# A change to a kernel

A Trainium2 kernel in raw Bass. Each change is traced through the code before it is run; then its result is given, and at the end why.

## The inputs

From the reference program:

~~~python
D_MODEL = 1024
BATCH = 1
SEQ = 512
DEPTH = 2
DEC_BATCH = 8
DEC_SEQ = 16
PAST_LEN = 256
CHUNK = 64
MIX_WIDTH = D_MODEL
RET_WIDTH = MIX_WIDTH // 2
CONV_WIDTH = MIX_WIDTH - RET_WIDTH
N_RET_HEADS = 4
RET_HEAD_DIM = RET_WIDTH // N_RET_HEADS
CONV_K = 3
D_FF = 4 * D_MODEL
ROPE_BASE = 10000.0
RMS_EPS = 1e-6
GN_EPS = 1e-5
IN_COLS = 4 * RET_WIDTH + 3 * CONV_WIDTH
SPLITS = [RET_WIDTH, 2 * RET_WIDTH, 3 * RET_WIDTH, 4 * RET_WIDTH,
          4 * RET_WIDTH + CONV_WIDTH, 4 * RET_WIDTH + 2 * CONV_WIDTH]
kernel_name = "hymba_retention_shortconv_stream_step"
_drawn_inputs = setup_inputs
def setup_inputs(seed: int = 0) -> dict:
    key = jax.random.key(seed)
    ks = jax.random.split(key, 13)
    f32 = jnp.float32
    nrm = jax.random.normal
    return {
        "x_prompt": nrm(ks[0], (BATCH, SEQ, D_MODEL), f32),
        "x_sample": nrm(ks[1], (DEC_BATCH, DEC_SEQ, D_MODEL), f32),
        "state_ret": 0.1 * nrm(ks[2], (DEPTH, DEC_BATCH, N_RET_HEADS, RET_HEAD_DIM, RET_HEAD_DIM), f32),
        "state_conv": nrm(ks[3], (DEPTH, DEC_BATCH, CONV_K - 1, CONV_WIDTH), f32),
        "ln1_w": 1.0 + 0.02 * nrm(ks[4], (DEPTH, D_MODEL), f32),
        "w_in": nrm(ks[5], (DEPTH, D_MODEL, IN_COLS), f32) * D_MODEL ** -0.5,
        "conv_w": nrm(ks[6], (DEPTH, CONV_WIDTH, CONV_K), f32) * CONV_K ** -0.5,
        "ret_norm_w": 1.0 + 0.02 * nrm(ks[7], (DEPTH, RET_WIDTH), f32),
        "w_out": nrm(ks[8], (DEPTH, MIX_WIDTH, D_MODEL), f32) * MIX_WIDTH ** -0.5,
        "ln2_w": 1.0 + 0.02 * nrm(ks[9], (DEPTH, D_MODEL), f32),
        "w_mlp_up": nrm(ks[10], (DEPTH, D_MODEL, D_FF), f32) * D_MODEL ** -0.5,
        "w_mlp_down": nrm(ks[11], (DEPTH, D_FF, D_MODEL), f32) * D_FF ** -0.5,
        "ln_f_w": 1.0 + 0.02 * nrm(ks[12], (D_MODEL,), f32),
    }
def setup_inputs(seed=0):
    import zlib
    import numpy as np
    out = dict(_drawn_inputs(seed))
    spreads = {}
    factors = {'ret_norm_w': 5.777, 'ln_f_w': 8.339, 'ln2_w': 3.457}
    for name, (base, spread) in spreads.items():
        noise = np.random.default_rng([zlib.crc32(name.encode()), seed]).standard_normal(out[name].shape)
        drawn = base * np.exp(spread * noise) if base else spread * noise
        out[name] = __import__('jax').numpy.asarray(drawn.astype(out[name].dtype))
    for name, factor in factors.items():
        out[name] = (out[name] * factor).astype(out[name].dtype)
    return out
~~~

## The kernel

This version passes the check below. Parts that the changes do not touch are left out, as marked.

~~~python
import math
import numpy as np
import concourse.bass as bass
from concourse import mybir
from contextlib import ExitStack
DEPTH, D, TOK, SEQ, NB, NS = 2, 1024, 640, 512, 8, 16
P = 128
NT = TOK // P
SAMPLE = NT - 1
KT = D // P
H, HD, RW, CW = 4, 128, 512, 512
FT = CW // P
HALF = TOK // 2
NBLK = 4 * D // 1024
# ... lines 15 to 18 left out
ORDER = [SAMPLE, 0, 1, 2, 3]
# ... lines 20 to 65 left out
B11, B21, SUM_1112, SUM_111222, SUM_1222, B22, SUM_ALL = range(PRODUCTS)
SAMPLE_PARTS = [1, 0, 2]
SAMPLE_PART = {B11: 0, B21: 1, SUM_1222: 0, B22: 2}
QUADS = 2 * NBLK + 2
# ... lines 70 to 85 left out
def mlp_steps():
    out = []
    for b in range(OUT, NBLK):
        for i in range(PRODUCTS):
            out += [("up", b, i, h) for h in range(2)]
        for i in range(PRODUCTS):
            if i in (SUM_1222, B22):
                out.append(("down sample", b, i))
            out += [("down", b, i, h, pair) for h in range(2) for pair in range(2)]
            if i in (B11, B21):
                out.append(("down sample", b, i))
# ... lines 97 to 99 left out
def half_used(item, h):
# ... lines 101 to 104 left out
    return STEP["down sample", b, i] if i in (B11, B21) else STEP["down", b, i, h, 1]
X_ADDS = ([(B11, p) for p in range(2)] + [(B21, "sample")]
          + [(i, p) for i in (B21, SUM_1112, SUM_111222, SUM_1222) for p in range(2)] + [(B22, "sample")]
          + [(i, p) for i in (B22, SUM_ALL) for p in range(2)])
def x_adds_to(b, i, which):
    return (b + 1) * len(X_ADDS) + X_ADDS.index((i, which)) + 1
# ... lines 111 to 121 left out
def program(nc, x_p, x_s, state_ret, state_conv, norm_rows, ln2_w, w_in, conv_w, ret_w, w_out, w_up, w_down,
# ... lines 123 to 127 left out
    with ctx:
        KB = 1024
        at = [(nc.sbuf_base + 31) // 32 * 32]
# ... lines 131 to 140 left out
        x_wide = place("x", [P, NT, D + 2], f32)
        x, x_eps = x_wide[:, :, 0:D], x_wide[:, :, 0:D + 1]
        def x_left(t):
            first = t * (D + 2)
            return x_wide[:].rearrange("p t c -> p (t c)")[:, first - 1:first + D // 2]
# ... lines 146 to 167 left out
        squares_out = place("squares_out", [P, 2, D + 2], f32, inner_at)
# ... lines 169 to 188 left out
        xn_wide = place("xn", [P, 2, D + 2], f32, temp_at)
        xn = xn_wide[:, :, 0:D]
# ... lines 191 to 205 left out
        squares_2 = place("squares_2", [P, 2, D + 2], f32, norm_at + 20 * KB)
# ... lines 207 to 225 left out
        norm_row = place("norm_row", [P, D], f32)
# ... lines 227 to 231 left out
        right_sums = place("right_sums", [P, 2], f32)
        y_right = place("y_right", [P, 2, D // 2], f32, norm_at)
# ... lines 234 to 238 left out
        minus_half, plus_half = halves_of[:, 0:H], halves_of[:, H:]
# ... lines 240 to 303 left out
            def at(self, layer, n):
                assert not isinstance(n, int) or n + self.start > 0
                return layer * self.per_layer + (n + self.start)
# ... lines 307 to 312 left out
        norm_row_in = Signal("norm_row_in", 32)
# ... lines 314 to 320 left out
        step_done = Signal("step_done", len(STEPS), start=1)
# ... lines 322 to 336 left out
        product_copied = Signal("product_copied", (NBLK + 1) * len(COPIES))
        hidden_summed = Signal("hidden_summed", (NBLK + 1) * len(C_SUMS))
        hidden_mixed = Signal("hidden_mixed", 2 * (NBLK + 1))
        last_relu = Signal("last_relu", 2 * NBLK)
        quarter_relu = Signal("quarter_relu", 3 * NBLK)
        hidden_ready = Signal("hidden_ready", 5 * NBLK)
        mid_hi = Signal("mid_hi", 3 * (NBLK + 1))
        mid_lo = Signal("mid_lo", 3 * (NBLK + 1))
        mid_diff = Signal("mid_diff", NBLK + 1)
        a_diff = Signal("a_diff", len(DIFFS) * (NBLK + 1))
        a_hi = Signal("a_hi", PRODUCTS * (NBLK + 1))
        a_lo = Signal("a_lo", PRODUCTS * (NBLK + 1))
        x_added = Signal("x_added", (NBLK + 1) * len(X_ADDS), start=1)
# ... lines 350 to 383 left out
        right_root = ctx.enter_context(nc.semaphore("right_root"))
        tile_weighted = ctx.enter_context(nc.semaphore("tile_weighted"))
        tile_scaled = ctx.enter_context(nc.semaphore("tile_scaled"))
        right_squares = ctx.enter_context(nc.semaphore("right_squares"))
        right_weighted = ctx.enter_context(nc.semaphore("right_weighted"))
# ... lines 389 to 403 left out
        def settle(eng):
            eng.sem_inc(waits_passed, 1)
        @block.sync
        def _(sp):
# ... lines 408 to 411 left out
            def refill(layer, quad, products):
                for i in products:
                    sp.wait_ge(half_lo.sem, half_lo.at(layer, 2 * ((quad - 1) * PRODUCTS + i) + 2))
                    settle(sp)
                    load_quarter(layer, quad, {B21: "11", SUM_1222: "12", B22: "21", SUM_ALL: "22"}[i])
            def load_unit(layer, chunk, half, src, index):
                if chunk is not None:
                    sp.wait_ge(w_lo_ready.sem, w_lo_ready.at(layer, made(chunk - 1, half)))
                    settle(sp)
# ... lines 421 to 423 left out
            def load_norm_row(table, index):
                sp.dma_start(norm_row[:], table[bass.ds(index, 1), :].to_broadcast([P, D])).then_inc(
                    norm_row_in.sem, 16)
# ... lines 427 to 435 left out
            sp.dma_start(norm_row[:], norm_rows[0:1, :].to_broadcast([P, D])).then_inc(norm_row_in.sem, 16)
# ... lines 437 to 445 left out
            for layer in range(DEPTH):
# ... lines 447 to 450 left out
                settle(sp)
# ... lines 452 to 467 left out
                settle(sp)
# ... lines 469 to 480 left out
                settle(sp)
# ... lines 482 to 484 left out
                settle(sp)
# ... lines 486 to 496 left out
                sp.wait_ge(step_done.sem, step_done.at(layer, STEP["up", NBLK - 1, SUM_ALL, 1] + 1))
                settle(sp)
                if layer < DEPTH - 1:
                    next_layer = nc.s_assert_within(
                        layer + 1, 0, DEPTH - 1,
                        skip_runtime_bounds_check_because="the branch is taken for layer < DEPTH - 1 only")
# ... lines 503 to 505 left out
                settle(sp)
                for i in range(2):
                    sp.wait_ge(state_out[i].sem, state_out[i].at(layer, 32))
                    settle(sp)
            for p in range(NT):
# ... lines 511 to 513 left out
                else:
                    sp.wait_ge(xn_ready.sem, xn_ready.at(DEPTH, p + (p < 2)))
# ... lines 516 to 518 left out
                else:
                    sp.dma_start(dst[:, 0:D // 2], x[:, t, 0:D // 2]).then_inc(y_out, 16)
                if p == 3:
                    sp.wait_ge(right_scaled, 1)
                    sp.dma_start(dst[:, D // 2:], y_right[:, 0]).then_inc(y_out, 16)
            sp.wait_ge(y_out, 16 * (NT + 2))
        @block.tensor
        def _(pe):
# ... lines 527 to 556 left out
            def turn(layer, what):
# ... lines 558 to 579 left out
                if kind == "past":
                    pe.wait_ge(past_in.sem, past_in.at(layer, 16))
                    settle(pe)
# ... lines 583 to 640 left out
            for layer in range(DEPTH):
# ... lines 642 to 712 left out
                def wait_banks(b, i, h):
# ... lines 714 to 722 left out
                    elif i == B11:
                        pe.wait_ge(x_added.sem, x_added.at(layer, x_adds_to(b - 1, B22, ("sample", 1)[h])))
                    elif i == B21:
                        pe.wait_ge(x_added.sem, x_added.at(layer, x_adds_to(b - 1, (SUM_ALL, B21)[h], 1)))
# ... lines 727 to 779 left out
                def down(b):
                    for i in range(PRODUCTS):
                        if i == SUM_1222:
                            pe.wait_ge(x_added.sem, x_added.at(layer, x_adds_to(b, B21, "sample")))
                        if i in (SUM_1222, B22):
                            down_sample(b, i)
                        for h in range(2):
                            for pair in range(2):
                                if h == 0:
# ... lines 789 to 803 left out
                                    else:
                                        read = {SUM_111222: B11, SUM_1222: SUM_111222, B22: SUM_1112,
                                                SUM_ALL: SUM_1222}[i]
                                        pe.wait_ge(x_added.sem, x_added.at(layer, x_adds_to(b, read, pair)))
# ... lines 808 to 810 left out
                                if b == NBLK - 1 and i == SUM_ALL and (h, pair) == (0, 0):
                                    pe.wait_ge(x_added.sem, x_added.at(layer, x_adds_to(b, B21, 1)))
                                    if layer < DEPTH - 1:
# ... lines 814 to 847 left out
                for b in range(NBLK):
# ... lines 849 to 851 left out
        def _(act):
# ... lines 853 to 864 left out
            def square(layer, base, p, tile):
# ... lines 866 to 869 left out
                nc.scalar.activation((squares_2 if base else xn_wide)[:, p % 2, 0:D + 1], x_eps[:, tile], ACT.Square,
                                     scale=MEAN, accum_out=sums[:, p:p + 1]).then_inc(squares.sem, 1)
# ... lines 872 to 912 left out
            def square1(layer, p):
                act.wait_ge(x_in[ORDER[p]], 16)
                act.wait_ge(x_added.sem, x_added.at(layer, 0))
# ... lines 916 to 936 left out
            for layer in range(DEPTH):
# ... lines 938 to 952 left out
                    act.wait_ge(small_done.sem, small_done.at(layer, SMALL["S", 0] + 1))
# ... lines 954 to 1081 left out
                def out_square(p):
                    done = [(B22, "sample"), (B22, 0), (B22, 1), (SUM_ALL, 0), (SUM_ALL, 1)][p]
                    act.wait_ge(x_added.sem, x_added.at(layer, x_adds_to(OUT, *done)))
                    square(layer, NT, p, ORDER[p])
                def square_hidden(b, hh, of, scale):
# ... lines 1087 to 1089 left out
                    nc.scalar.activation(hh, hh, ACT.Square).then_inc(hidden_ready.sem, 1)
                def last_half(b, h):
# ... lines 1092 to 1095 left out
                    nc.scalar.activation(hh, hh, ACT.Square).then_inc(hidden_ready.sem, 1)
                def mid_hi_of(b, n):
# ... lines 1098 to 1103 left out
                    if b != OUT:
                        product = {0: SUM_1222, 1: B21, 2: B22}[n]
                        act.wait_ge(step_done.sem, step_done.at(layer, STEP["down sample", b - 1, product] + 1))
# ... lines 1107 to 1166 left out
                        square_hidden(b, up11, B21, 1.0)
                        copy_product(b, SUM_111222, 1)
                        in_diff_hi_of(3)
                        weight_half(item + 5, 0)
                    else:
                        weight_half(item + 1, 1)
                        weight_half(item + 2, 0)
                        copy_product(b, B11, 0)
                        weight_half(item + 2, 1)
                        copy_product(b, B11, 1)
                        weight_half(item + 3, 0)
                        weight_half(item + 3, 1)
                        square_hidden(b, up11, B21, 1.0)
                        copy_product(b, SUM_1112, 0)
                        weight_half(item + 4, 0)
                        copy_product(b, SUM_1112, 1)
                        weight_half(item + 4, 1)
                        copy_product(b, SUM_111222, 0)
                        weight_half(item + 5, 0)
                        copy_product(b, SUM_111222, 1)
                    weight_half(item + 5, 1)
                    a_item_hi(b, B11)
                    weight_half(item + 6, 0)
                    weight_half(item + 6, 1)
                    weight_half(item + 7, 0)
                    square_hidden(b, up22, SUM_1222, -1.0)
                    weight_half(item + 7, 1)
                    square_hidden(b, up12, B22, -1.0)
                    last_half(b, 0)
                    a_item_hi(b, B21)
                    weight_half(item + 8, 0)
                def down(b):
                    item = down_item(b, 0)
                    if b != OUT:
                        last_half(b, 1)
                        mid_hi_of(b, 1)
                        mid_hi_of(b, 0)
                    weight_half(item + 1, 1)
                    a_item_hi(b, SUM_1112)
                    weight_half(item + 2, 0)
                    weight_half(item + 2, 1)
                    a_item_hi(b, SUM_111222)
                    mid_hi_of(b, 2)
                    weight_half(item + 3, 0)
                    weight_half(item + 3, 1)
                    weight_half(item + 4, 0)
                    weight_half(item + 4, 1)
                    a_item_hi(b, SUM_1222)
                    weight_half(item + 5, 0)
                    weight_half(item + 5, 1)
                    a_item_hi(b, B22)
                    weight_half(item + 6, 0)
                    weight_half(item + 6, 1)
                    a_item_hi(b, SUM_ALL)
                    if b == OUT:
                        out_square(0)
                        weight_half(item + 7, 0)
                        out_square(1)
                        out_square(2)
                        for p in range(3):
                            read_tile(p)
                        weight_half(item + 7, 1)
                    elif b < NBLK - 1:
                        weight_half(item + 7, 0)
                        weight_half(item + 7, 1)
                        weight_half(item + 8, 0)
                a_item_hi(OUT, B11)
                weight_half(PRODUCTS, 0)
                first_tap(2)
                weight_half(PRODUCTS, 1)
                first_tap(3)
                read_turn(layer, ("tail",))
                a_item_hi(OUT, B21)
                weight_half(PRODUCTS + 1, 0)
                mid_hi_of(OUT, 1)
                mid_hi_of(OUT, 0)
                down(OUT)
                for b in range(NBLK):
                    up(b)
                    down(b)
# ... lines 1247 to 1252 stand in the diff
                    for c in range(2):
                        read_turn(layer + 1, ("n1", 0, c))
                    act.wait_ge(x_added.sem, x_added.at(layer, x_adds_to(NBLK - 1, B22, 1)))
                    square(layer + 1, 0, 2, ORDER[2])
                    act.wait_ge(half_lo.sem, half_lo.at(layer, 2 * ITEMS))
                    split_first(layer + 1, 1)
                    for c in range(2):
                        read_turn(layer + 1, ("n1", 1, c))
            act.wait_ge(x_added.sem, x_added.at(DEPTH - 1, x_adds_to(NBLK - 1, B22, 1)))
# ... lines 1262 to 1271 stand in the diff
            xx = x[:, ORDER[2]]
            nc.scalar.activation(xx, xx, ACT.Copy, scale=rstd[:, 2:3]).then_inc(tile_scaled, 1)
            act.wait_ge(tile_scaled, 1)
            for p in (3, 4):
                act.wait_ge(x_added.sem, x_added.at(DEPTH - 1, x_adds_to(NBLK - 1, SUM_ALL, p - 3)))
                act.wait_ge(right_root, p - 2)
                nc.scalar.activation(squares_out[:, 0, 0:D // 2 + 1] if p == 3 else squares_out[:, 1, 0:D // 2 + 1], x_left(ORDER[p]),
                                     ACT.Square, scale=MEAN, accum_out=sums[:, p:p + 1]).then_inc(squares.sem, 1)
            for p in (3, 4):
                act.wait_ge(rstd_ready.sem, rstd_ready.at(DEPTH, p + 1))
                act.wait_ge(right_weighted, p - 2)
                nc.scalar.activation(y_right[:, p - 3], y_right[:, p - 3], ACT.Copy, scale=rstd[:, p:p + 1]
                                     ).then_inc(right_scaled, 1)
            t = ORDER[4]
            act.wait_ge(right_scaled, 2)
            act.dma_start(y_p[0, t * P:(t + 1) * P, D // 2:], y_right[:, 1]).then_inc(y_out, 16)
        @block.gpsimd
        def _(pool):
            nc.gpsimd.memset(minus_half, -0.5).then_inc(half_ready, 1)
            nc.gpsimd.memset(plus_half, 0.5).then_inc(half_ready, 1)
            nc.gpsimd.memset(x_wide[:, :, D:D + 1], math.sqrt(D * LN_EPS)).then_inc(half_ready, 1)
            pool.wait_ge(half_ready, 3)
            eps_n, turn_of = [0], [0]
            def rstd_of(out, tmp, src, scale, eps, done):
                settle(pool)
                nc.gpsimd.tensor_scalar(tmp, src, scale, eps, ALU.mult, ALU.add).then_inc(eps_step.sem, 1)
                eps_n[0] += 1
                pool.wait_ge(eps_step.sem, eps_step.at(turn_of[0], eps_n[0]))
                nc.gpsimd.tensor_tensor(out, tmp, minus_half[:, 0:tmp.shape[1]], ALU.pow).then_inc(done.sem, 1)
            def row_rstd(layer, base, p):
                pool.wait_ge(squares.sem, squares.at(layer, base + p + 1))
                settle(pool)
                nc.gpsimd.tensor_tensor(rstd[:, p:p + 1], sums[:, p:p + 1], minus_half[:, 0:1], ALU.pow
                                        ).then_inc(rstd_ready.sem, 1)
            def rotate(layer, stage, p, dst, done):
                pool.wait_ge(vector_read.sem, vector_read.at(layer, MIX_VECTOR.index(GROUP[stage, p]) + 1))
                a = dst.rearrange("p (h c f) -> p h c f", h=H, c=2)
                b = rope_tmp[:].rearrange("p (h c f) -> p h c f", h=H, c=2)
                nc.gpsimd.tensor_tensor(a[:, :, 0], a[:, :, 0], b[:, :, 1], ALU.subtract)
                nc.gpsimd.tensor_tensor(a[:, :, 1], a[:, :, 1], b[:, :, 0], ALU.add).then_inc(done.sem, 1)
            def decay_k(layer, p):
                if p == 0:
                    pool.wait_ge(consts_in, 16)
                pool.wait_ge(turned.sem, turned.at(layer, TURN["k", p] + 1))
                kk = k_rot[:, ORDER[p]].rearrange("p (h f) -> p h f", h=H)
                nc.gpsimd.tensor_tensor(kk, kk, k_decay[:, int(p == 0)].unsqueeze(2).to_broadcast([P, H, HD]),
                                        ALU.mult).then_inc(k_decayed.sem, 1)
            def spread_q(layer, h):
                pool.wait_ge(turn_read.sem, turn_read.at(layer, TURN["q", 0] + 1))
                if h == 0:
                    pool.wait_ge(spread_zero.sem, spread_zero.at(layer, 1))
                else:
                    pool.wait_ge(small_done.sem, small_done.at(layer, SMALL["so", h - 1] + 1))
                settle(pool)
                ins = nc.gpsimd.tensor_copy(diagonal_blocks(q_spread), sample_cols(qT_s[:, h]))
                ins.then_inc(q_spread_ready.sem, 1)
            def spread_v(layer, h):
                if h >= 1:
                    pool.wait_ge(small_done.sem, small_done.at(layer, SMALL["sb", h - 1] + 1))
                vv = v[:, SAMPLE, h * HD:(h + 1) * HD]
                nc.gpsimd.tensor_tensor(v_spread[:], vv.unsqueeze(1).to_broadcast([P, NB, HD]),
                                        stream_of.unsqueeze(2).to_broadcast([P, NB, HD]), ALU.mult
                                        ).then_inc(v_spread_ready.sem, 1)
            def diagonal_blocks(t):
                a = t[:].rearrange("p b t -> p (b t)")
                a = a[:, 0:NB * (P + NS)] if NB * (P + NS) <= NB * P else a
                return bass.AP(tensor=a.tensor, offset=a.offset, ap=[list(a.ap[0]), [P + NS, NB], [1, NS]])
            def finish_o(layer, p):
                pool.wait_ge(o_normed.sem, o_normed.at(layer, STAT[p] + 1))
                if STAT[p] == 0:
                    pool.wait_ge(layer_rows_in.sem, layer_rows_in.at(layer, 32))
                oo = o[:, ORDER[p]]
                nc.gpsimd.tensor_tensor(oo, oo, ret_row[:], ALU.mult).then_inc(o_scaled.sem, 1)
            def group_norm(layer, p):
                pool.wait_ge(group_stats.sem, group_stats.at(layer, STAT[p] + 1))
                rstd_of(group_rstd[:], group_var[:], group_mv[:, :, 1], 1.0, GN_EPS, group_rstd_ready)
# ... lines 1348 to 1353 stand in the diff
                eps_n[0], turn_of[0] = 0, layer
                pool.wait_ge(step_done.sem, step_done.at(layer, 0))
                settle(pool)
                nc.gpsimd.memset(q_spread[:], 0.0).then_inc(spread_zero.sem, 1)
                for p in range(NT):
                    if 2 < p + 2 < NT:
                        row_rstd(layer, 0, p + 2)
                    rotate(layer, "K", p, k_rot[:, ORDER[p]], k_rotated)
                for p in range(NT):
                    decay_k(layer, p)
                pool.wait_ge(scalar_read.sem, scalar_read.at(layer, 1))
                spread_v(layer, 0)
                for p in range(NT):
                    if p == 2:
                        spread_q(layer, 0)
                    if p == 4:
                        serve_streams(layer, 1)
                    rotate(layer, "Q", p, q_rot[:, p % 2], q_rotated)
                serve_streams(layer, 2)
                group_norm(layer, 1)
                finish_o(layer, 1)
                serve_streams(layer, 3)
                for p in (2, 3, 0, 4):
                    group_norm(layer, p)
                    finish_o(layer, p)
                def add_onto(quad, onto, name, done):
                    settle(pool)
                    pool.dma_start(raws[:, slot_of(quad, onto)], quad_weights(layer, quad, name),
                                   accum_op=ALU.add).then_inc(done.sem, 16)
                def add_half(h):
                    quad, i = BY_DMA
                    pool.wait_ge(half_lo.sem, half_lo.at(layer, 2 * (quad * PRODUCTS + B11) + h + 1))
                    settle(pool)
                    pool.dma_start(raw_half(quad, "11", h), quad_weights(layer, quad, "12")[:, :, h * 256:(h + 1) * 256],
                                   accum_op=ALU.add).then_inc(first_summed[h].sem, 16)
                for quad in range(QUADS):
                    if quad == BY_DMA[0]:
                        slot = slot_of(quad, "12")
                        pool.wait_ge(slot_in[slot].sem, slot_in[slot].at(layer, 16 * (quad + 1)))
                    else:
                        pool.wait_ge(weights_summed.sem, weights_summed.at(layer, sums_to(quad, SUM_1112, 1)))
                    add_onto(quad, "12", "22", onto_12)
                    pool.wait_ge(half_lo.sem, half_lo.at(layer, 2 * (quad * PRODUCTS + SUM_111222) + 2))
                    add_onto(quad, "11", "21", onto_11)
                    if quad == 1:
                        for t in range(3):
                            row_rstd(layer, NT, t)
                        add_half(0)
                        for t in range(3, NT):
                            row_rstd(layer, NT, t)
# ... lines 1404 to 1415 stand in the diff
        def _(dve):
            dve.sem_inc(vector_read.sem, 1)
            dve.sem_inc(x_added.sem, 1)
            f = lambda t: t.bitcast(f32)
            def split_unit(layer, chunk, half, part=None):
                ks = slice(0, 4) if part is None else slice(2 * part, 2 * part + 2)
                if part != 1:
                    dve.wait_ge(w_hi_ready.sem, w_hi_ready.at(layer, made(chunk, half)))
                ins = nc.vector.tensor_tensor(w_of(chunk, half, 1)[:, ks], w_raw[:, half, ks], f(w_of(chunk, half, 0)[:, ks]),
                                              ALU.subtract)
                if part != 0:
                    ins.then_inc(w_lo_ready.sem, 1)
            def split_first(layer, half, pieces=range(PIECES)):
                for k in pieces:
                    dve.wait_ge(w_hi_ready.sem, w_hi_ready.at(layer, made(0, half, k)))
                    nc.vector.tensor_tensor(w_of(0, half, 1)[:, k], w_raw[:, half, k], f(w_of(0, half, 0)[:, k]),
                                            ALU.subtract).then_inc(w_lo_ready.sem, 1)
            def split_chunk(layer, chunk):
                for half in range(2):
                    split_unit(layer, chunk, half)
            def normalise(layer, base, p, tile, row_count):
                dve.wait_ge(rstd_ready.sem, rstd_ready.at(layer, base + p + 1))
                dve.wait_ge(norm_row_in.sem, norm_row_in.at(layer, row_count))
                nc.vector.scalar_tensor_tensor(out=xn[:, p % 2], in0=x[:, tile], scalar=rstd[:, p:p + 1],
                                               in1=norm_row[:], op0=ALU.mult, op1=ALU.mult).then_inc(xn_ready.sem, 1)
            def normalise_last(p, width=D):
                dve.wait_ge(rstd_ready.sem, rstd_ready.at(DEPTH, p + 1))
                dve.wait_ge(norm_row_in.sem, norm_row_in.at(DEPTH, 16))
                xx = x[:, ORDER[p], 0:width]
                nc.vector.scalar_tensor_tensor(out=xx, in0=xx, scalar=rstd[:, p:p + 1], in1=norm_row[:, 0:width],
                                               op0=ALU.mult, op1=ALU.mult).then_inc(xn_ready.sem, 1)
            def weigh_tile():
                dve.wait_ge(norm_row_in.sem, norm_row_in.at(DEPTH, 16))
                dve.wait_ge(squares.sem, squares.at(DEPTH, 3))
                xx = x[:, ORDER[2]]
                nc.vector.tensor_tensor(xx, xx, norm_row[:], ALU.mult).then_inc(tile_weighted, 1)
            def weigh_right(p):
                nc.vector.tensor_tensor(y_right[:, p - 3], x[:, ORDER[p], D // 2:], norm_row[:, D // 2:], ALU.mult
                                        ).then_inc(right_weighted, 1)
            def read_n2_lo(tile, c, src):
                for half, cols, of in n2_parts(tile):
                    if half and c == 0:
                        continue
                    hi, lo = mlp_in[SUM_ALL if half else (B11, B21)[c]]
                    ins = nc.vector.tensor_tensor(lo[:, :, cols], src[:, :, of], f(hi[:, :, cols]), ALU.subtract)
                    if half:
                        ins = nc.vector.tensor_tensor(t_diff[:, :, cols], t21[:, :, cols], src[:, :, of], ALU.subtract)
                ins.then_inc(turn_lo.sem, 1)
            def read_turn_lo(layer, what):
                n = TURN[what]
                src = turned_in(what)[:].rearrange("p (k t) -> p k t", k=4)
                if what[0] == "n2":
                    dve.wait_ge(turn_read.sem, turn_read.at(layer, n + 1))
                    read_n2_lo(ORDER[what[1]], what[2], src)
                    return
                p, c = what[1:]
                ks, tile = slice(4 * c, 4 * c + 4), ORDER[p]
                hi, lo = norm_hi, norm_lo
                cols = norm_cols(tile)
                dve.wait_ge(turn_read.sem, turn_read.at(layer, n + 1))
                nc.vector.tensor_tensor(lo[:, ks, cols], src, f(hi[:, ks, cols]), ALU.subtract
                                        ).then_inc(turn_lo.sem, 1)
            def wait_group(layer, n):
                dve.wait_ge(group_done.sem, group_done.at(layer, n + 1))
            def rope(layer, stage, p, dst, done):
                n = GROUP[stage, p]
                src = mix_bank[n % 3][:].rearrange("p (h f) -> p h f", f=HD // 2)
                wait_group(layer, n)
                if (stage, p) == ("K", 0):
                    dve.wait_ge(consts_in, 16)
                if stage == "Q" and p >= 2:
                    dve.wait_ge(turned.sem, turned.at(layer, TURN["q", p - 2] + 1))
                tab = [cos_sin[:, ORDER[p], c].unsqueeze(1).to_broadcast([P, 2 * H, HD // 2]) for c in range(2)]
                nc.vector.tensor_tensor(dst.rearrange("p (h f) -> p h f", f=HD // 2), src, tab[0], ALU.mult)
                if (stage, p) != ("K", 0):
                    prev = done.at(layer, p) if p else k_rotated.at(layer, NT)
                    dve.wait_ge((done if p else k_rotated).sem, prev)
                nc.vector.tensor_tensor(rope_tmp[:].rearrange("p (h f) -> p h f", f=HD // 2), src, tab[1], ALU.mult
                                        ).then_inc(vector_read.sem, 1)
            def stats(layer, p):
# ... lines 1496 to 1504 left out
                settle(dve)
# ... lines 1506 to 1558 left out
            def add_to_x(layer, b, i, which):
                if which == "sample":
                    dve.wait_ge(step_done.sem, step_done.at(layer, STEP["down sample", b, i] + 1))
# ... lines 1562 to 1570 left out
                nc.vector.tensor_tensor(xx, xx, src[:], op).then_inc(x_added.sem, 1)
            normalise(0, 0, 0, ORDER[0], 16)
# ... lines 1573 to 1576 left out
            normalise(0, 0, 1, ORDER[1], 16)
# ... lines 1578 to 1580 left out
            normalise(0, 0, 2, ORDER[2], 16)
            for layer in range(DEPTH):
                for p in range(NT):
# ... lines 1584 to 1586 left out
                    if 2 < p + 2 < NT:
                        normalise(layer, 0, p + 2, ORDER[p + 2], 16)
# ... lines 1589 to 1824 left out
                def up(b):
# ... lines 1826 to 1828 left out
                    if b == 0:
                        weight_half(item, 1)
                        normalise(layer, NT, 3, ORDER[3], 32)
                        weight_half(item + 1, 0)
                        normalise(layer, NT, 4, ORDER[4], 32)
# ... lines 1834 to 1857 left out
                        weight_sum(q, SUM_111222, 1)
                        hidden_sum(b, B21, 0)
                        weight_half(item + 3, 0)
                        hidden_sum(b, B21, 1)
                        weight_half(item + 3, 1)
                        weight_half(item + 4, 0)
                        weight_half(item + 4, 1)
                    hidden_mix(b, 0)
                    if b == 0:
                        in_diff_lo_of(3)
                    weight_half(item + 5, 0)
                    hidden_mix(b, 1)
                    weight_half(item + 5, 1)
                    a_item_lo(b, B11)
                    hidden_sum(b, SUM_1222, 0)
                    weight_half(item + 6, 0)
                    hidden_sum(b, SUM_1222, 1)
                    weight_half(item + 6, 1)
                    hidden_sum(b, B22, 0)
                    hidden_sum(b, B22, 1)
                    weight_half(item + 7, 0)
                    weight_sum(q + 1, SUM_1112, 0)
                    weight_half(item + 7, 1)
                    weight_sum(q + 1, SUM_1112, 1)
                    a_item_lo(b, B21)
                    weight_half(item + 8, 0)
                def down(b):
                    q, item = 2 * b + 3, down_item(b, 0)
                    if b != OUT:
                        sample_lo(b, 1)
                        sample_lo(b, 0)
                    a_difference(b, SUM_1112)
                    weight_half(item + 1, 1)
                    sample_difference(b)
                    a_difference(b, SUM_1222)
                    for p in range(2):
                        add_to_x(layer, b, B11, p)
                    a_item_lo(b, SUM_1112)
                    a_difference(b, SUM_111222)
                    weight_half(item + 2, 0)
                    weight_half(item + 2, 1)
                    weight_sum(q, SUM_111222, 0)
                    weight_sum(q, SUM_111222, 1)
                    sample_lo(b, 2)
                    a_item_lo(b, SUM_111222)
                    a_difference(b, B22)
                    weight_half(item + 3, 0)
                    weight_half(item + 3, 1)
                    add_to_x(layer, b, B21, "sample")
                    weight_half(item + 4, 0)
                    for p in range(2):
                        add_to_x(layer, b, B21, p)
                    weight_half(item + 4, 1)
                    for p in range(2):
                        add_to_x(layer, b, SUM_1112, p)
                    a_item_lo(b, SUM_1222)
                    for p in range(2):
                        add_to_x(layer, b, SUM_111222, p)
                    weight_half(item + 5, 0)
                    weight_half(item + 5, 1)
                    a_item_lo(b, B22)
                    weight_half(item + 6, 0)
                    for p in range(2):
                        add_to_x(layer, b, SUM_1222, p)
                    weight_half(item + 6, 1)
                    a_item_lo(b, SUM_ALL)
                    add_to_x(layer, b, B22, "sample")
                    if b == OUT:
                        add_to_x(layer, b, B22, 0)
                        normalise(layer, NT, 0, ORDER[0], 32)
                        add_to_x(layer, b, B22, 1)
                        weight_half(item + 7, 0)
                        normalise(layer, NT, 1, ORDER[1], 32)
                        read_turn_lo(layer, ("n2", 0, 0))
                        dve.wait_ge(turned.sem, turned.at(layer, TURN["n2", 0, 1] + 1))
                        normalise(layer, NT, 2, ORDER[2], 32)
                        read_turn_lo(layer, ("n2", 0, 1))
                        read_tile_lo(1)
                        read_tile_lo(2)
                        return
# ... lines 1938 to 1945 stand in the diff
                        weight_half(item + 7, 1)
                        weight_sum(q + 1, SUM_1112, 1)
                        weight_half(item + 8, 0)
                for ft in range(FT):
                    dve.wait_ge(tap0_ready.sem, tap0_ready.at(layer, ft + 1))
                    zp, zs = z[:, ft % 2, 0:SEQ], sample_cols(z[:, ft % 2, SEQ:TOK])
                    for tap in (1, 2):
                        w = conv_taps[:, ft, tap:tap + 1]
                        nc.vector.scalar_tensor_tensor(out=zp, in0=u[:, ft, tap:tap + SEQ], scalar=w, in1=zp,
                                                       op0=ALU.mult, op1=ALU.add)
                        nc.vector.scalar_tensor_tensor(out=zs, in0=u_sample(ft, tap), scalar=w, in1=zs,
                                                       op0=ALU.mult, op1=ALU.add).then_inc(tap_step.sem, 1)
                        dve.wait_ge(tap_step.sem, tap_step.at(layer, 2 * ft + tap))
                    for half in range(2):
                        n = GROUP["B", ft, half]
                        wait_group(layer, n)
                        of = bank[B_BANKS[n - GROUP["B", 0, 0]]]
                        for to, first, width in ((SEQ + 64 * half, (256, 0)[half], 64), (256 * half, (0, 64)[half], 256)):
                            ins = nc.vector.tensor_tensor(hidden[:, 1, ft, to:to + width], z[:, ft % 2, to:to + width],
                                                          of[:, first:first + width], ALU.mult)
                        ins.then_inc(vector_read.sem, 1)
                        if (ft, half) == (FT - 1, 0):
                            a_item_lo(OUT, B21)
                    if ft == 0:
                        a_item_lo(OUT, B11)
                        weight_half(PRODUCTS, 0)
                    elif ft == 1:
                        weight_half(PRODUCTS, 1)
                        weight_sum(1, SUM_1112, 0)
                    elif ft == 2:
                        weight_sum(1, SUM_1112, 1)
                weight_half(PRODUCTS + 1, 0)
                sample_lo(OUT, 1)
                sample_lo(OUT, 0)
                down(OUT)
                for b in range(NBLK):
                    up(b)
                    down(b)
                if layer < DEPTH - 1:
                    split_first(layer + 1, 0)
                    normalise(layer + 1, 0, 1, ORDER[1], 16)
                    for c in range(2):
                        read_turn_lo(layer + 1, ("n1", 0, c))
                    for p in range(2):
                        add_to_x(layer, NBLK - 1, SUM_ALL, p)
                    split_first(layer + 1, 1)
                    normalise(layer + 1, 0, 2, ORDER[2], 16)
                    for c in range(2):
# ... lines 1994 to 2003 stand in the diff
    pos = np.concatenate([np.arange(SEQ), np.tile(256 + np.arange(NS), NB)]).astype(np.float32)
    half = HD // 2
    inv = (10000.0 ** (-np.arange(half, dtype=np.float64) / half)).astype(np.float32)
    ang = (pos[:, None] * inv[None, :]).astype(np.float64)
    cos_sin = np.stack([np.cos(ang), np.sin(ang)], 1).reshape(NT, P, HD).transpose(1, 0, 2)
    g = 1.0 - 2.0 ** (-5.0 - np.arange(H))
    m = np.arange(P)
    scale = HD ** -0.5
    masks, q_decay, k_decay = [], [], []
    for chunk in (P, NS):
        i = m % chunk
        same = (m[:, None] // chunk == m[None, :] // chunk) & (m[:, None] <= m[None, :])
        masks.append((scale * g[None, :, None] ** -(i[:, None, None] + 1.0) * same[:, None, :]).reshape(P, H * P))
        q_decay.append(g[None, :] ** (i[:, None] + 1.0))
        k_decay.append(scale * g[None, :] ** (chunk - 1.0 - i[:, None]))
    stream = (m[:, None] // NS == np.arange(NB)[None, :])
    return np.concatenate([np.eye(P), cos_sin.reshape(P, NT * HD), *masks, *q_decay, *k_decay, stream],
                          1).astype(np.float32)
def kernel(**inputs):
    import concourse.bacc as bacc
    from concourse.bass_utils import run_bass_kernel_spmd
    a = {k: np.ascontiguousarray(v) for k, v in inputs.items()}
    a["norm_rows"] = np.concatenate([a.pop("ln1_w"), a.pop("ln_f_w")[None, :]], 0)
    a["consts"] = shape_constants()
    nc = bacc.Bacc("TRN2", target_bir_lowering=False, num_devices=1, dynamic_dma_scratch_size=2048)
    names = ["x_prompt", "x_sample", "state_ret", "state_conv", "norm_rows", "ln2_w", "w_in", "conv_w",
             "ret_norm_w", "w_out", "w_mlp_up", "w_mlp_down", "consts"]
    args = [nc.dram_tensor("in_" + n, a[n].shape, mybir.dt.float32, kind="ExternalInput").ap() for n in names]
    outs = [("y_p", (1, SEQ, D)), ("y_s", (NB, NS, D)), ("ret_p", (DEPTH, 1, H, HD, HD)), ("conv_p", (DEPTH, 1, 2, CW)),
            ("ret_s", (DEPTH, NB, H, HD, HD)), ("conv_s", (DEPTH, NB, 2, CW))]
    args += [nc.dram_tensor("out_" + n, s, mybir.dt.float32, kind="ExternalOutput").ap() for n, s in outs]
    program(nc, *args)
    r = run_bass_kernel_spmd(nc, [{"in_" + n: a[n] for n in names}], core_ids=[0])
    return tuple(r.results[0]["out_" + n] for n, _ in outs)
~~~

## The check

Each version is built for the chip and then run in the instruction-level simulator with its race detector on. The run must end, and the outputs must be finite and agree with the reference within bounds. A version can fail by a data race, a semaphore race, a deadlock, NaN or inf, wrong values, a read of memory that it has not written, or a refusal by the build. The simulator fills memory that was never written with NaN and refuses most reads of bytes that still belong to an earlier tile. The race detector takes semaphore waits and drains, with what follows from them, as order. Queue order serves between TensorE's matmuls and transposes, except in the row-tile case below; on another engine it does not order a compute instruction's write after an earlier compute instruction's read, whatever the distance. It also counts as data races, when nothing orders them, two engines on one PSUM bank and 32-partition quadrant, reads included; two matmuls from different row tiles of one tiling mode into one bank and quadrant; and two Pool instructions in which different Q7 cores both read or both write the same 16 partitions, the cores being counted from each operand's start partition. A wait on an engine's compute instruction covers its earlier compute instructions. Most reads of SBUF or PSUM bytes last written under another tensor's name are refused, padding included.

## Change 1, to the kernel above

~~~diff
--- before.py
+++ after.py
@@ -1247,6 +1247,11 @@
                 for p in range(2):
                     act.wait_ge(x_added.sem, x_added.at(layer, x_adds_to(NBLK - 1, B22, ("sample", 0)[p])))
                     square(layer + 1, 0, p, ORDER[p])
+                    if p == 0 and layer == DEPTH - 1:
+                        for q in (3, 4):
+                            nc.scalar.activation(squares_out[:, 1, 0:D // 2 + 1], x_eps[:, ORDER[q], D // 2:], ACT.Square,
+                                                 accum_out=right_sums[:, q - 3:q - 2]).then_inc(right_squares, 1)
+                            act.wait_ge(right_squares, q - 2)
                 if layer < DEPTH - 1:
                     act.wait_ge(half_lo.sem, half_lo.at(layer, 2 * (ITEMS - 1)))
                     split_first(layer + 1, 0)
@@ -1262,10 +1267,6 @@
             nc.scalar.activation(squares_out[:, 0, 0:D + 1], x_eps[:, ORDER[2]], ACT.Square, scale=MEAN,
                                  accum_out=sums[:, 2:3]
                                  ).then_inc(squares.sem, 1)
-            for p in (3, 4):
-                nc.scalar.activation(squares_out[:, 1, 0:D // 2 + 1], x_eps[:, ORDER[p], D // 2:], ACT.Square,
-                                     accum_out=right_sums[:, p - 3:p - 2]).then_inc(right_squares, 1)
-                act.wait_ge(right_squares, p - 2)
             act.wait_ge(squares.sem, squares.at(DEPTH, 3))
             act.wait_ge(tile_weighted, 1)
             act.wait_ge(rstd_ready.sem, rstd_ready.at(DEPTH, 3))
@@ -1348,6 +1349,12 @@
             def serve_streams(layer, h):
                 spread_q(layer, h)
                 spread_v(layer, h)
+            def right_roots():
+                for p in (3, 4):
+                    pool.wait_ge(right_squares, p - 2)
+                    settle(pool)
+                    nc.gpsimd.tensor_tensor(x_left(ORDER[p])[:, 0:1], right_sums[:, p - 3:p - 2], plus_half[:, 0:1], ALU.pow
+                                            ).then_inc(right_root, 1)
             for p in range(3):
                 row_rstd(0, 0, p)
             for layer in range(DEPTH):
@@ -1404,12 +1411,9 @@
                         add_half(1)
                 for p in range(3):
                     row_rstd(layer + 1, 0, p)
+                    if p == 0 and layer == DEPTH - 1:
+                        right_roots()
                 assert eps_n[0] == eps_step.per_layer
-            for p in (3, 4):
-                pool.wait_ge(right_squares, p - 2)
-                settle(pool)
-                nc.gpsimd.tensor_tensor(x_left(ORDER[p])[:, 0:1], right_sums[:, p - 3:p - 2], plus_half[:, 0:1], ALU.pow
-                                        ).then_inc(right_root, 1)
             for p in (3, 4):
                 row_rstd(DEPTH, 0, p)
         @block.vector
@@ -1938,8 +1942,13 @@
                     if b < NBLK - 1:
                         weight_half(item + 7, 0)
                         weight_sum(q + 1, SUM_1112, 0)
+                    if b == NBLK - 1 and layer == DEPTH - 1:
+                        dve.wait_ge(norm_row_in.sem, norm_row_in.at(DEPTH, 16))
+                        weigh_right(3)
+                        weigh_right(4)
+                        normalise(layer + 1, 0, 0, ORDER[0], 16)
                     add_to_x(layer, b, B22, 0)
-                    if b == NBLK - 1:
+                    if b == NBLK - 1 and layer < DEPTH - 1:
                         normalise(layer + 1, 0, 0, ORDER[0], 16)
                     add_to_x(layer, b, B22, 1)
                     if b < NBLK - 1:
@@ -1994,10 +2003,8 @@
                         read_turn_lo(layer + 1, ("n1", 1, c))
             normalise(DEPTH, 0, 1, ORDER[1], 16)
             weigh_tile()
-            weigh_right(3)
             for p in range(2):
                 add_to_x(DEPTH - 1, NBLK - 1, SUM_ALL, p)
-            weigh_right(4)
             normalise_last(3, D // 2)
             normalise_last(4, D // 2)
 def shape_constants():
~~~

### Trace

**Step 1. The hunks.**
- ScalarE, last layer: after `square(layer + 1, 0, 0, ORDER[0])`, two right-half squares for q = 3, 4. Touches `squares_out[:, 1]`, `x_eps`, `right_sums`, `right_squares`.
- ScalarE tail: the same two squares leave, with their waits on `right_squares`.
- GpSimd: a helper `right_roots` writes `x_left(...)[:, 0:1]` and increments `right_root`.
- GpSimd loop: the helper is called after `row_rstd(DEPTH, 0, 0)`; the old block goes.
- VectorE, last block of the last layer: a wait on `norm_row_in`, `weigh_right(3)`, `weigh_right(4)` and `normalise(layer + 1, 0, 0, ...)` come before `add_to_x(layer, b, B22, 0)`.
- VectorE tail: both `weigh_right` calls leave.

**Step 2. Is the right half of tiles 2 and 3 final when it is squared?**
`ORDER = [SAMPLE, 0, 1, 2, 3]`, so q = 3, 4 are tiles 2 and 3. The seven products have the names of Winograd's scheme. In that scheme the lower-right quadrant takes P1, the 111222, the 1222 and the 1112 products. The B22 product goes to the upper right and SUM_ALL to the lower left.

`out_square` agrees: it ties tiles 0 and 1 to `(B22, 0)`, `(B22, 1)` and tiles 2 and 3 to `(SUM_ALL, 0)`, `(SUM_ALL, 1)`. The old tail also squared the right halves without waiting for SUM_ALL. The body that picks the columns in `add_to_x` is left out. On this reading the last add into the right half of tiles 2 and 3 is `SUM_1222`.

`X_ADDS` has 16 entries. From zero, (SUM_1222, 0) is 9, (SUM_1222, 1) is 10, (B22, "sample") is 11, (B22, 0) and (B22, 1) are 12 and 13, and SUM_ALL is 14 and 15. ScalarE has waited for `x_adds_to(NBLK - 1, B22, "sample")`, which counts index 11. VectorE's `down` issues both SUM_1222 adds before the sample add, so that wait covers them. The squares read settled values.

**Step 3. Does VectorE read its own adds too early?**
`weigh_right(3)` reads `x[:, 2, 512:]`. The add before it was `add_to_x(..., SUM_1222, 0)` on the same engine. The Trainium skill's Vector engine page warns that a same-engine read after a write can be stale, and says that one intervening Vector op removed the effect. Behind the SUM_1222 adds stand `weight_half(item + 6, 1)`, `a_item_lo(b, SUM_ALL)` and the sample add, for both tiles. Several Vector instructions lie between, so the measured stale tail does not reach. The detector's stated extra rule is for a write after a read; SUM_ALL's later writes to these tiles are on the left half. No conflict shows, though no printed wait carries this particular edge; it leans on distance.

**Step 4. Can the moved `normalise` stall the chain?**
VectorE waits for `rstd_ready.at(DEPTH, 1)`. GpSimd gives it after `squares.at(DEPTH, 1)`. ScalarE gives that after (B22, "sample"), which VectorE has already issued. ScalarE then runs the two right squares, which depend only on x, and its next wait is (B22, 0), issued by VectorE after `normalise`. GpSimd, after the first `row_rstd`, waits for `right_squares` 1 and 2, given before ScalarE reaches p = 1, and then for the second square. The lines in which SyncE loads the row are left out, but the value 2·32 + 16 = 80 is the one the old code awaited at nearly the same place. The printed waits close no cycle.

**Step 5. Is `xn[:, 0]` free for the earlier write?**
`normalise` writes `xn[:, 0]`. The square for p = 0 already writes `xn_wide[:, 0, 0:D + 1]` after the sample add alone, before and after the change. The path square, `squares`, GpSimd, `rstd_ready`, VectorE orders the new write behind that write. `add_to_x(B22, 0)` touches tile 0, while `normalise` reads the sample tile. The `xn_ready` counts stay: the sample tile gives 1, tile 0 gives 2, and the last two give 3 and 4, as `p + (p < 2)` expects.

**Step 6. `squares_out[:, 1]` is written earlier.**
It is placed at `inner_at`, and what shares that address is left out. The old write came after (B22, 1); the new one comes after (B22, "sample"), when TensorE may still run B22's ordinary steps. ScalarE's and VectorE's splits of the operands are finished by then: `a_item_lo(b, SUM_ALL)` precedes the sample add on VectorE, and `a_item_hi` precedes on ScalarE. A TensorE operand placed there would be a hazard, and the printed lines name none. This stays open, not found.

Within ScalarE, the second write to `squares_out[:, 1]` follows `act.wait_ge(right_squares, 1)`, and the later p = 4 write follows the wait for 2. Those writes are ordered.

**Step 7. `y_right` is written earlier.**
It lies at `norm_at`, 2·512·4 = 4096 bytes per partition. The normalised input of the mixer lives there by name, and `squares_2` uses the same region 20 KiB further on. No next layer exists, so no `n1` turn refills it. Whatever MLP operand may sit there is left out. The old `weigh_right(3)` already wrote its half before the SUM_ALL adds, so for slot 0 only readers from B22's ordinary steps are newly exposed; slot 1 is also newly exposed to SUM_ALL's. The printed lines show no such reader.

ScalarE reads `y_right[:, p - 3]` after `right_weighted` 1 and 2, which VectorE still gives in the order 3, 4. That closes the consumer side.

**Step 8. The pad column.**
`x_left(t)` starts at flat column t·1026 − 1, so its first element is column 1025 of the preceding tile: tile 1 for t = 2, tile 2 for t = 3. Adds use columns 0 to 1023 and `x_eps` stops at 1024, so the earlier GpSimd write meets no other access. ScalarE reads it after `act.wait_ge(right_root, p - 2)`, and it is written under x's own name. `right_sums` is read after `right_squares`, with one incrementing engine. The operands are all SBUF and [P, 1], legal for GpSimd.

`x_eps[:, q, 512:]` is 513 columns and matches `0:D // 2 + 1`. The epsilon column is counted once, since the left square takes 512 columns plus the root. The values match the old ones.

**Step 9. Guards.**
Each moved piece runs once: ScalarE's `p == 0 and layer == DEPTH - 1`, GpSimd's same guard, and VectorE's `b == NBLK - 1 and layer == DEPTH - 1`. `normalise` for p = 0 runs either in the new branch or under `layer < DEPTH - 1`, never both. `eps_n` is not touched by `right_roots`, so the assertion holds. The removed waits on `right_squares` move with their squares.

**Step 10. Weighing.**
Counts, order and values hold on the printed lines. The riskiest new access is `weigh_right` and the right squares reading tiles 2 and 3 before the B22 adds; ScalarE's `x_adds_to(NBLK - 1, B22, "sample")`, which lies past both SUM_1222 adds, closes it there, and on VectorE the queue distance does. The unseen sharers of `inner_at` and `norm_at` leave a data race as the main doubt. The forecast is a pass.

Verdict before the run: it passes the check (chance of passing: 66 in 100).

### Result

The version failed with a data race.

~~~text
RaceCondition: Single-core race (core 0)
READ(x_49) without proper synchronization with prior op WRITE(x_49) which is DVE instruction #1212, but this READ is only synchronized with DVE instructions through #1209.
Prior Instruction I-14119 : DVE TensorTensor wait:S[step_done]>=451 out=[dt.float32@x_49_set+2564:[[5130, 128], [1, 512]]] in=[dt.float32@x_49_set+2564:[[5130, 128], [1, 512]], dt.float32@pair2_set:[[1024, 128], [1, 512]]] op=AluOpType.subtract  update:S[x_added]++1
Current Instruction I-14129 : DVE TensorTensor wait:S[norm_row_in]>=80 out=[dt.float32@y_right_133_set:[[1024, 128], [1, 512]]] in=[dt.float32@x_49_set+2564:[[5130, 128], [1, 512]], dt.float32@norm_row_127_set+512:[[1024, 128], [1, 512]]] op=AluOpType.mult  update:S[right_weighted]++1
~~~

## Trying a fix

The message sets VectorE write #1212, a subtract into x at element 2564, against the read in I-14129, whose wait `norm_row_in` >= 80 and update `right_weighted` mark it as `weigh_right(3)`. As 2·1026 + 512 = 2564, both touch the right half of tile 2. By trace step 2's reading the write is `add_to_x(layer, b, SUM_1222, 0)`. Step 3 saw that no printed wait carries this edge and trusted distance; the detector orders VectorE only through #1209. The change set it off by putting both `weigh_right` calls before `normalise`, whose `rstd_ready` wait would have carried the order. `weigh_right(4)` has the same gap behind `(SUM_1222, 1)`. A VectorE wait for that later add's `x_added` count covers both; swapping with `normalise` would make the weighing depend on the GpSimd root.

~~~diff
--- before.py
+++ after.py
@@ -1945,4 +1945,5 @@
                     if b == NBLK - 1 and layer == DEPTH - 1:
                         dve.wait_ge(norm_row_in.sem, norm_row_in.at(DEPTH, 16))
+                        dve.wait_ge(x_added.sem, x_added.at(layer, x_adds_to(b, SUM_1222, 1)))
                         weigh_right(3)
                         weigh_right(4)
~~~

The new wait asks for index 10 plus one in the last block's counts, so it covers both SUM_1222 adds before either right half is read. VectorE has issued those adds already, so no deadlock can follow, and its later increments of `x_added` come after the wait. No count changes. The remaining risk is a second race: unseen sharers of `norm_at` and `inner_at` now meet earlier writes to `y_right` and `squares_out[:, 1]`. A pass is likelier than not. Chance of passing: 77 in 100.

The patched version passed the check.

The pass bears out the missing order on VectorE: the new wait counts index 10, the later SUM_1222 add, so on step 2's reading of the left-out body of `add_to_x` it covers both tiles with no more adds than needed. That removes the race that the check reports and keeps every move of the change; VectorE gives up only running past those adds unfinished. The unseen sharers of `norm_at` and `inner_at` raised no race in this run; the patched version was not run on a chip.

## Why change 1 failed

The rule that decides is the check's: semaphore waits and drains, with what follows from them, give order, and among compute instructions queue order serves only between TensorE's matmuls and transposes, except in the check's row-tile case.

The previous place was protected: `weigh_tile` waits for `squares.at(DEPTH, 3)`, which ScalarE gives after `x_adds_to(NBLK - 1, B22, 1)`, past the SUM_1222 adds.

On a chip, the Trainium skill's Vector engine page measured such stale reads and found that one intervening Vector instruction removes them. At least the SUM_1222 add for p = 1 and the sample add intervene, so by that measurement only the checker objects; not run on a chip.

The trace in hindsight. Step 3 went wrong. It wrote "No conflict shows, though no printed wait carries this particular edge; it leans on distance". It took the sentence about a write after an earlier read as the detector's only rule for one engine. The check's text already gives queue order to TensorE alone, so a VectorE read after a VectorE write of the same bytes needs a wait or a drain. Listing VectorE's waits between the SUM_1222 adds and `weigh_right(3)`, and asking what each covers, would have shown no printed one that covers those adds.

Step 10 repeated the error with "on VectorE the queue distance does", and its claim that order holds on the printed lines is false for this edge. Step 9 checked that the `right_squares` waits moved with their squares, but did not ask which waits the moved `weigh_right` calls lost, among them `weigh_tile`'s wait for `squares` and the `rstd_ready` waits of the two `normalise` calls that used to precede them. Step 2 covers ScalarE's read, but its wait sits on ScalarE's queue and orders nothing for VectorE's read.

To carry over. When a read on an engine other than TensorE is moved ahead of the wait that used to precede it, find a wait or a drain before the new place that covers the last write of those bytes, also where the same engine made that write; intervening instructions do not count as order for this checker.
